# Two-layer trunk: spatial gating, dilated attention, convolutional feed-forward blocks, final norm

A Trainium2 kernel in raw Bass, and a series of changes to it. Each change is traced through the code, then its result is given.

Weights arrive as 784 units of eight 128×128 tiles in a ring of four raw buffers. ACT makes the high float32r part of each unit and the DVE makes the low part, both running ahead of the PE, which multiplies unit by unit and counts `units_done`. Finished pairs of output tiles leave PSUM through an ACT copy into `hc` and a DVE addition into `tsum`. Further ACT, DVE and Pool steps then apply norms, Gelu, gating, the three-tap convolution with Silu, rotary embedding and softmax. Single or double SBUF buffers such as `gu`, `hidden`, `sq`, `QK` and `VT` are shared by successive pairs, blocks or heads, and counting semaphores order the engines; many of the loops are `Fori` loops whose waits use register values.

## The inputs

The reference program's inputs, by name, type and shape:

~~~text
x: float32 [1, 256, 2048]
a_ln: float32 [1, 2048]
a_w_in: float32 [1, 2048, 4096]
a_sgu_ln_g: float32 [1, 2048]
a_sgu_ln_b: float32 [1, 2048]
a_w_s: float32 [1, 16, 128, 128]
a_b_s: float32 [1, 16, 128]
a_w_out: float32 [1, 2048, 2048]
b_ln: float32 [1, 2048]
b_w_qkv: float32 [1, 2048, 9216]
b_w_o: float32 [1, 1024, 2048]
ffn_ln: float32 [2, 2048]
ffn_w_gate: float32 [2, 2048, 5632]
ffn_w_up: float32 [2, 2048, 5632]
ffn_conv_w: float32 [2, 3, 5632]
ffn_conv_b: float32 [2, 5632]
ffn_w_down: float32 [2, 5632, 2048]
final_ln: float32 [2048]
~~~

## The kernel

This version passes the check below. Parts that the changes do not touch are left out, as marked.

~~~python
from contextlib import ExitStack
import numpy as np
import concourse.bass as bass
from concourse import mybir
F32 = mybir.dt.float32
F32R = mybir.dt.float32r
ACT = mybir.ActivationFunctionType
ALU = mybir.AluOpType
AX_X = mybir.AxisListType.X
P = 128
S = 256
D = 2048
KT = D // P
FFN = 5632
FB = FFN // P
HEADS = 8
GROUPS = 3
E = 128
CHUNK = 128
EPS = 1e-6
ROT = E // 4
HALF = ROT // 2
THETA = 500000.0
DILATIONS = ((128, 1), (512, 4), (2048, 16))
MASKED = -1e30
UT = 8
RING = 4
AHEAD = 2
UC = UT * P
U_V = 0
U_U = U_V + KT * KT // UT
U_AO = U_U + KT * KT // UT
U_F0 = U_AO + KT * KT // UT
U_D0 = U_F0 + 2 * FB * KT // UT
U_QKV = U_D0 + KT * FB // UT
HEAD_UNITS = 3 * GROUPS * KT // UT
U_WO = U_QKV + HEADS * HEAD_UNITS
U_F1 = U_WO + KT * HEADS // UT
U_D1 = U_F1 + 2 * FB * KT // UT
UNITS = U_D1 + KT * FB // UT
P_V = 0
P_U = P_V + KT // 2
P_AO = P_U + KT // 2
P_F0 = P_AO + KT // 2
P_D0 = P_F0 + FB
P_WO = P_D0 + KT // 2
P_F1 = P_WO + KT // 2
P_D1 = P_F1 + FB
C_ALN, C_SG, C_SB, C_BLN = 0, KT, 2 * KT, 3 * KT
C_FLN = 4 * KT
C_FIN = 6 * KT
C_CONV = 7 * KT
VECS = C_CONV + 2 * 4 * FB
GAINS = {0: C_ALN, 1: C_FLN, 2: C_BLN, 3: C_FLN + KT}
NORM_PAIRS = KT // 2
def pair_of(j):
    return bass.ds(2 * j, 2)
def one(c):
    return bass.ds(c, 1)
def gx_step(j):
    return 18 + 2 * j if j < NORM_PAIRS - 1 else 34
def wait_pos(eng, semaphore, value):
    if not isinstance(value, int) or value > 0:
        eng.wait_ge(semaphore, value)
Q0 = GROUPS * P
SC = Q0 + GROUPS * S
def trunk(nc, w_stream, x_t, vecs_d, ws_t, bs_row, mask_d, rope_d, out_t):
    with ExitStack() as ctx:
        def sb(name, shape, dt=F32):
            return ctx.enter_context(nc.sbuf_tensor(name, shape, dt))
        def sem(name):
            return ctx.enter_context(nc.semaphore(name))
# ... lines 73 to 77 left out
        X = sb("X", [P, KT, 2 * S], F32R)
# ... lines 79 to 89 left out
        act_g = sb("act_g", [P, S])
        hidden = sb("hidden", [P, S])
        ident = sb("ident", [P, P])
        arena_at = nc.sbuf_base
        arena_bytes = FB * 2 * S * 4
        sb("arena", [P, FB * 2 * S])
        def place(name, at, shape, dt=F32):
            assert at + int(np.prod(shape[1:])) * 4 <= arena_bytes
            return nc.alloc_sbuf_tensor_at(name, shape, dt, offset=arena_at + at)
        hid = place("hid", 0, [P, FB, 2 * S], F32R)
        BLK = S * 4
        V = place("V", 0, [P, KT, S])
        U = place("U", KT * BLK, [P, KT, S])
        GX = place("GX", 2 * KT * BLK, [P, KT, 2 * S], F32R)
        at = 4 * KT * BLK
        WS = place("WS", at, [P, KT, P])
        BS = place("BS", at + 8 * BLK, [P, KT, P])
# ... lines 107 to 111 left out
        OX = place("OX", 0, [P, HEADS, 2 * S], F32R)
        at = HEADS * 2 * BLK
        QK = [place(f"QK{i}", at + i * 6 * BLK, [P, GROUPS, 2, S]) for i in range(2)]
        at += 12 * BLK
        VT = [place(f"VT{i}", at + i * 3 * BLK, [P, GROUPS, 2, P]) for i in range(2)]
# ... lines 117 to 128 left out
        Y = nc.alloc_sbuf_tensor_at("Y", [P, KT, S], F32, offset=x_at)
        acc = [ctx.enter_context(nc.psum_tensor(f"acc{i}", [P, 2, 2 * S], F32)) for i in range(2)]
        sc_ps = ctx.enter_context(nc.psum_tensor("sc_ps", [P, 3, 512], F32))
        sc_flat = sc_ps[:, :, :].rearrange("p b c -> p (b c)")
        misc = ctx.enter_context(nc.psum_tensor("misc", [P, 512], F32))
# ... lines 134 to 151 left out
        hcopied = sem("hcopied")
        pair_summed = sem("pair_summed")
        pair_taken = sem("pair_taken")
        x_hi = sem("x_hi")
        x_ready = sem("x_ready")
        squared = sem("squared")
        ss_clear = sem("ss_clear")
        ss_added = sem("ss_added")
        ms_ready = sem("ms_ready")
        rms_ready = sem("rms_ready")
        rinv_ready = sem("rinv_ready")
        gelued = sem("gelued")
        v_added = sem("v_added")
        mean_ready = sem("mean_ready")
# ... lines 166 to 183 left out
        tap0 = sem("tap0")
        silued = sem("silued")
        hid_made = sem("hid_made")
        hid_hi = sem("hid_hi")
        hid_ready = sem("hid_ready")
        qk_hcopied = sem("qk_hcopied")
        qk_summed = sem("qk_summed")
# ... lines 191 to 200 left out
        vh_ready = sem("vh_ready")
        scored = sem("scored")
        masked = sem("masked")
        maxed = sem("maxed")
        exped = sem("exped")
        rsum_inv = sem("rsum_inv")
        normed = sem("normed")
        p_turned = sem("p_turned")
        pt_ready = sem("pt_ready")
        attended = sem("attended")
        o_hi = sem("o_hi")
        o_ready = sem("o_ready")
        y_ready = sem("y_ready")
        y_done = sem("y_done")
        def vec(c):
            return vecs[:, c:c + 1]
        def over(ap, n):
            return ap[:, None, :].broadcast_to([P, n, S])
# ... lines 219 to 221 left out
            def load(u, q, slot):
                sp.dma_start(raw[slot][:, :], w_stream[u, :, :]).then_inc(raw_landed[slot], 16)
# ... lines 224 to 234 left out
        def _(pool):
# ... lines 236 to 243 left out
            def norm_sums(n, pairs):
                if n:
                    pool.wait_ge(ms_ready, n)
                nc.gpsimd.memset(ssum[:, :], 0.0).then_inc(ss_clear, 1)
                pool.wait_ge(ss_clear, n + 1)
                with pool.Fori(0, pairs) as i:
                    pool.wait_ge(squared, pairs * n + 1 + i)
                    if n:
                        pool.wait_ge(ss_added, pairs * n + i)
                    nc.gpsimd.tensor_tensor(ssum[:, :], ssum[:, :], sq[:, :, :].rearrange("p a b -> p (a b)"),
                                            ALU.add).then_inc(ss_added, 1)
            def first_sums():
                nc.gpsimd.memset(ssum[:, :], 0.0).then_inc(ss_clear, 1)
                pool.wait_ge(ss_clear, 1)
                for i in range(KT // 2):
                    pool.wait_ge(squared, 1 + i)
                    if i:
                        pool.wait_ge(ss_added, i)
                    nc.gpsimd.tensor_tensor(ssum[:, :], ssum[:, :], sq[:, :, :].rearrange("p a b -> p (a b)"),
                                            ALU.add).then_inc(ss_added, 1)
            first_sums()
            pool.wait_ge(ws_landed, 16)
            nc.gpsimd.affine_select(out=WS[:, :, :], in_=WS[:, :, :], compare_op=ALU.is_ge, fill=0.0,
                                    base=0, pattern=[[0, KT], [1, P]], channel_multiplier=-1).then_inc(ws_masked, 1)
            for p in range(KT // 2):
                pool.wait_ge(gelued, p + 1)
                if p:
                    pool.wait_ge(v_added, p)
# ... lines 272 to 283 left out
            for j in range(KT // 2):
                pool.wait_ge(gelued, P_U + j + 1)
                pool.wait_ge(mix_ready, 2 * j + 2)
                nc.gpsimd.tensor_tensor(U[:, 2 * j:2 * j + 2, :], U[:, 2 * j:2 * j + 2, :],
# ... lines 288 to 297 left out
        def _(act):
            def split_step(first, s, rounds=0):
                c = first + s + AHEAD
                slot, q = c % RING, rounds + c // RING
                act.wait_ge(raw_landed[slot], 16 * q + 16)
                wait_pos(act, units_done, RING * rounds + (c + 1 - RING))
                nc.scalar.activation(w_hi[slot][:, :], raw[slot][:, :], ACT.Copy).then_inc(hi_ready, 1)
            def settled():
                act.wait_ge(vecs_landed, 16)
            def high_copy(pair, s, done):
                act.wait_ge(units_done, done)
                nc.scalar.activation(hc[:, :, :], acc[s][:, :, 0:S], ACT.Copy).then_inc(hcopied, 1)
            def square_pair(n, pr):
                nc.scalar.activation(sq[:, :, :], h[:, pair_of(pr), :], ACT.Square).then_inc(squared, 1)
            def norm_pair(n, pr):
                wait_pos(act, ss_added, NORM_PAIRS * n + pr)
                settled()
                for b in range(2):
                    nc.scalar.activation(X[:, 2 * pr + b, 0:S], h[:, 2 * pr + b, :], ACT.Copy,
                                         scale=vecs[:, one(GAINS[n] + 2 * pr + b)]).then_inc(x_hi, 1)
                square_pair(n, pr)
            def rms(n):
                act.wait_ge(ms_ready, n + 1)
                nc.scalar.activation(std[:, :], misc[:, 0:S], ACT.Sqrt, bias=eps[:, :]).then_inc(rms_ready, 1)
            def gelu_evac(pair, pr, stage, s, dst, done):
                if stage == 0:
                    high_copy(pair, s, done)
                if stage == 1:
                    act.wait_ge(pair_taken, pair + 1)
                    settled()
                    nc.scalar.activation(dst[:, pair_of(pr), :], gu[:, :, 2:S + 2], ACT.Gelu_apprx_tanh)\
                        .then_inc(gelued, 1)
            def residual(n, pair, pr, stage, s, done):
                if stage == 0:
                    high_copy(pair, s, done)
                if stage == 1:
                    act.wait_ge(pair_taken, pair + 1)
                    if n < 4:
                        norm_pair(n, pr)
                    else:
                        act.wait_ge(ss_added, NORM_PAIRS * n + pr)
                        for b in range(2):
                            nc.scalar.activation(Y[:, 2 * pr + b, :], h[:, 2 * pr + b, :], ACT.Copy,
                                                 scale=vecs[:, one(C_FIN + 2 * pr + b)]).then_inc(y_ready, 1)
                        square_pair(n, pr)
            def ffn_evac(layer, pair, j, stage, s, done):
                f = FB * layer + j
                cv = C_CONV + 4 * FB * layer
                if stage == 0:
                    high_copy(pair, s, done)
                if stage == 1:
                    act.wait_ge(pair_taken, pair + 1)
                    settled()
                    nc.scalar.activation(conv[:, :], gu[:, 0, 2:S + 2], ACT.Identity,
                                         bias=vecs[:, one(cv + 3 * FB + j)],
                                         scale=vecs[:, one(cv + 2 * FB + j)]).then_inc(tap2, 1)
                if stage == 2:
                    act.wait_ge(tap0, f + 1)
                    nc.scalar.activation(act_g[:, :], conv[:, :], ACT.Silu).then_inc(silued, 1)
                if stage == 3:
                    act.wait_ge(hid_made, f + 1)
                    settled()
                    nc.scalar.activation(hid[:, j, 0:S], hidden[:, :], ACT.Copy).then_inc(hid_hi, 1)
            def ffn(layer, u0, p0, ud, pd):
                rms(1 + 2 * layer)
                with act.Fori(0, FB // 2) as i:
                    for s in range(4, 12):
                        c = s // 4 - 1
                        split_step(u0, s, rounds=2 * i)
                        ffn_evac(layer, p0 + 2 * i + c, 2 * i + c, s % 4, c, u0 + 8 * i + 4 * (c + 1))
                def down(i, s, split):
                    c = s // 11 - 1
                    if split:
                        split_step(ud, s, rounds=11 * i)
                    if c >= 0 and s % 11 < 2:
                        residual(2 + 2 * layer, pd + 4 * i + c, 4 * i + c, s % 11, c % 2, ud + 44 * i + 11 * (c + 1))
                if layer == 0:
                    with act.Fori(0, 2) as i:
                        for s in range(4, 48):
# ... lines 377 to 388 left out
            act.wait_ge(cleared, 5)
            for pr in range(NORM_PAIRS):
                act.wait_ge(x_landed[pr // 2], 16)
                norm_pair(0, pr)
# ... lines 393 to 399 left out
            with act.Fori(0, KT // 4) as i:
                for s in range(4, 12):
                    c = s // 4 - 1
                    split_step(U_V, s, rounds=2 * i)
                    gelu_evac(P_V + 2 * i + c, 2 * i + c, s % 4, c, V, U_V + 8 * i + 4 * (c + 1))
            for k in range(4, KT * KT // UT + 4):
                split_step(U_U, k)
                j = k // 4 - 1
                if j == 6 and k % 4 == 1:
                    act.wait_ge(ln_added, 8)
                gelu_evac(P_U + j, j, k % 4, j % 2, U, U_U + 4 * (j + 1))
                if 5 <= k < 9:
                    c = k - 5
# ... lines 413 to 419 left out
                if 0 <= g < KT:
                    act.wait_ge(vn_turned, g + 1)
                    wait_pos(act, mixed, g - 1)
                    nc.scalar.activation(vt[g % 2][:, :, :].rearrange("p a b -> p (a b)"),
                                         turn_ps[g % 2], ACT.Copy).then_inc(vt_ready, 1)
                for jg in range(NORM_PAIRS):
                    if k == gx_step(jg):
                        act.wait_ge(gated, jg + 1)
# ... lines 428 to 445 left out
                        .then_inc(swapped, 1)
                    nc.scalar.activation(swap[2 * HALF:3 * HALF, :, :], QK[par][0:HALF, g, :, :], ACT.Copy)\
                        .then_inc(swapped, 1)
            def v_evac(h_, g):
                gi = GROUPS * h_ + g
                act.wait_ge(units_done, U_QKV + HEAD_UNITS * h_ + 6 * g + 6)
                act.wait_ge(qk_summed, gi + 1)
                nc.scalar.activation(hc[:, 0, :], acc[1][:, 0, 0:S], ACT.Copy).then_inc(vh_hcopied, 1)
            def v_turn(h_, g, par):
                gi = GROUPS * h_ + g
                act.wait_ge(vh_turned, gi + 1)
                nc.scalar.activation(VT[par][:, g, :, :].rearrange("p a b -> p (a b)"), misc[:, S:2 * S], ACT.Copy)\
                    .then_inc(vh_ready, 1)
            def softmax_exp(h_):
                for t, (a, b, _) in enumerate(score_parts):
                    act.wait_ge(maxed, 2 * h_ + t + 1)
                    nc.scalar.activation(sm[:, a:b], sm[:, a:b], ACT.Exp, bias=nmax[:, t:t + 1],
                                         accum_out=rsum[:, t:t + 1]).then_inc(exped, 1)
            def p_turn(h_):
                act.wait_ge(p_turned, h_ + 1)
                for a, b, c in score_parts:
                    nc.scalar.activation(pt[:, a:b], sc_flat[:, c:c + b - a], ACT.Copy).then_inc(pt_ready, 1)
            def head_out(h_):
                act.wait_ge(attended, h_ + 1)
                settled()
                nc.scalar.activation(OX[:, h_, 0:S], acc[1][:, 1, 0:S], ACT.Copy).then_inc(o_hi, 1)
            def head_step(h_, par, t, before, rounds=0, c0=0):
                split_step(U_QKV + c0, t, rounds=rounds)
                if before and t == 0:
                    v_evac(h_ - 1, 2)
                if before and t == 2:
                    v_turn(h_ - 1, 2, 1 - par)
# ... lines 478 to 514 left out
            rms(4)
        @block.vector
        def _(dve):
            def split_step(first, s, rounds=0):
                c = first + s + AHEAD
                slot = c % RING
                dve.wait_ge(hi_ready, RING * rounds + c + 1)
                nc.vector.tensor_tensor(w_lo[slot][:, :], raw[slot][:, :], w_hi[slot][:, :], ALU.subtract)\
                    .then_inc(lo_ready, 1)
            def sum_pair(pair, s):
                dve.wait_ge(hcopied, pair + 1)
                nc.vector.tensor_tensor(tsum[:, :, :], hc[:, :, :], acc[s][:, :, S:2 * S], ALU.add)\
                    .then_inc(pair_summed, 1)
            def inverse_rms(n):
                dve.wait_ge(rms_ready, n + 1)
                nc.vector.reciprocal(rinv[:, :], std[:, :]).then_inc(rinv_ready, 1)
                dve.wait_ge(rinv_ready, n + 1)
            def x_low(n, pr):
                for b in range(2):
                    dve.wait_ge(x_hi, KT * n + 2 * pr + b + 1)
                    nc.vector.scalar_tensor_tensor(X[:, 2 * pr + b, S:2 * S], h[:, 2 * pr + b, :],
                                                   vecs[:, one(GAINS[n] + 2 * pr + b)], X[:, 2 * pr + b, 0:S],
                                                   ALU.mult, ALU.subtract).then_inc(x_ready, 1)
            def scale_pair(pair, s):
                sum_pair(pair, s)
                dve.wait_ge(pair_summed, pair + 1)
                nc.vector.tensor_tensor(gu[:, :, 2:S + 2], tsum[:, :, :], over(rinv, 2), ALU.mult)\
                    .then_inc(pair_taken, 1)
            def residual(n, pair, pr, stage, s):
                if stage == 0:
                    sum_pair(pair, s)
                    dve.wait_ge(pair_summed, pair + 1)
                    nc.vector.tensor_tensor(h[:, pair_of(pr), :], h[:, pair_of(pr), :], tsum[:, :, :], ALU.add)\
                        .then_inc(pair_taken, 1)
                if stage == 1 and n < 4:
                    x_low(n, pr)
            def ffn_evac(layer, pair, j, stage, s):
                f = FB * layer + j
                cv = C_CONV + 4 * FB * layer
                if stage == 0:
                    scale_pair(pair, s)
                if stage == 1:
                    dve.wait_ge(tap2, f + 1)
                    nc.vector.scalar_tensor_tensor(conv[:, :], gu[:, 0, 1:S + 1], vecs[:, one(cv + FB + j)], conv[:, :],
                                                   ALU.mult, ALU.add).then_inc(tap1, 1)
                    dve.wait_ge(tap1, f + 1)
                    nc.vector.scalar_tensor_tensor(conv[:, :], gu[:, 0, 0:S], vecs[:, one(cv + j)], conv[:, :],
                                                   ALU.mult, ALU.add).then_inc(tap0, 1)
                if stage == 2:
                    dve.wait_ge(silued, f + 1)
                    dve.wait_ge(hid_ready, f + 1)
                    nc.vector.tensor_tensor(hidden[:, :], act_g[:, :], gu[:, 1, 2:S + 2], ALU.mult)\
                        .then_inc(hid_made, 1)
                if stage == 3:
                    dve.wait_ge(hid_hi, f + 1)
                    nc.vector.tensor_tensor(hid[:, j, S:2 * S], hidden[:, :], hid[:, j, 0:S], ALU.subtract)\
                        .then_inc(hid_ready, 1)
            def ffn(layer, u0, p0, ud, pd):
                inverse_rms(1 + 2 * layer)
                with dve.Fori(0, FB // 2) as i:
                    for s in range(4, 12):
                        c = s // 4 - 1
                        split_step(u0, s, rounds=2 * i)
                        ffn_evac(layer, p0 + 2 * i + c, 2 * i + c, s % 4, c)
                def down(i, s, split):
                    c = s // 11 - 1
                    if split:
                        split_step(ud, s, rounds=11 * i)
                    if c >= 0 and s % 11 < 2:
                        residual(2 + 2 * layer, pd + 4 * i + c, 4 * i + c, s % 11, c % 2)
                if layer == 0:
                    with dve.Fori(0, 2) as i:
                        for s in range(4, 48):
                            down(i, s, True)
                else:
                    for i in range(2):
                        for s in range(4, 48):
                            down(i, s, ud + 44 * i + s + AHEAD < UNITS)
            nc.vector.memset(hidden[:, :], 0.0).then_inc(hid_ready, 1)
            dve.wait_ge(vecs_landed, 16)
            for pr in range(NORM_PAIRS):
                x_low(0, pr)
                if pr == 1:
                    split_step(U_V, -2)
                if pr == 5:
                    split_step(U_V, -1)
            for s in range(4):
                split_step(U_V, s)
            inverse_rms(0)
            with dve.Fori(0, KT // 4) as i:
                for s in range(4, 12):
                    c = s // 4 - 1
                    split_step(U_V, s, rounds=2 * i)
                    if s % 4 == 0:
                        scale_pair(P_V + 2 * i + c, c)
            for k in range(4, KT * KT // UT + 4):
                split_step(U_U, k)
                j = k // 4 - 1
                if k % 4 == 0:
                    scale_pair(P_U + j, j % 2)
                if 4 <= k < 8:
                    c = k - 4
                    dve.wait_ge(mean_ready, 1)
                    nc.vector.tensor_tensor(V[:, 4 * c:4 * c + 4, :], V[:, 4 * c:4 * c + 4, :],
                                            over(misc[:, 0:S], 4), ALU.subtract).then_inc(centered, 1)
                if k == 11:
                    dve.wait_ge(ln_std, 1)
                    nc.vector.reciprocal(ln_rinv[:, :], std[:, :]).then_inc(ln_rinv_ready, 1)
                    dve.wait_ge(ln_rinv_ready, 1)
                g = k - 12
                if 0 <= g < KT:
# ... lines 626 to 632 left out
                if 0 <= g < KT:
# ... lines 634 to 636 left out
                    nc.vector.tensor_tensor(V[:, g, :].rearrange("p (n t) -> p n t", n=2),
                                            mix_ps[g % 2].rearrange("p (n t) -> p n t", n=2),
                                            BS[:, g, None, :].broadcast_to([P, 2, P]), ALU.add).then_inc(mix_ready, 1)
                for jg in range(NORM_PAIRS):
                    if k == gx_step(jg):
                        dve.wait_ge(gx_hi, jg + 1)
# ... lines 643 to 647 left out
                    split_step(U_AO, s, rounds=2 * i)
                    residual(1, P_AO + 2 * i + c, 2 * i + c, s % 4, c)
            ffn(0, U_F0, P_F0, U_D0, P_D0)
            def qk_evac(h_, g, stage, par):
                gi = GROUPS * h_ + g
                if stage == 0:
                    dve.wait_ge(qk_hcopied, gi + 1)
                    wait_pos(dve, vh_taken, gi)
                    nc.vector.tensor_tensor(tsum[:, :, :], hc[:, :, :], acc[0][:, :, S:2 * S], ALU.add)\
                        .then_inc(qk_summed, 1)
                    dve.wait_ge(qk_summed, gi + 1)
                    nc.vector.tensor_tensor(QK[par][:, g, :, :], tsum[:, :, :], over(rinv, 2), ALU.mult)\
                        .then_inc(qk_taken, 1)
                if stage == 1:
                    rows = 3 * HALF
                    dve.wait_ge(rope_landed, 16)
                    dve.wait_ge(swapped, 2 * gi + 2)
                    nc.vector.tensor_tensor(swap[0:rows, :, :], swap[0:rows, :, :],
                                            rope[0:rows, 1, None, :].broadcast_to([rows, 2, S]), ALU.mult)\
                        .then_inc(rope_sin, 1)
                    nc.vector.tensor_tensor(QK[par][0:rows, g, :, :], QK[par][0:rows, g, :, :],
                                            rope[0:rows, 0, None, :].broadcast_to([rows, 2, S]), ALU.mult)\
                        .then_inc(rope_cos, 1)
# ... lines 671 to 674 left out
            def v_evac(h_, g):
                gi = GROUPS * h_ + g
                dve.wait_ge(vh_hcopied, gi + 1)
                dve.wait_ge(qk_taken, gi + 1)
                nc.vector.tensor_tensor(tsum[:, 0, :], hc[:, 0, :], acc[1][:, 0, S:2 * S], ALU.add)\
                    .then_inc(vh_summed, 1)
                dve.wait_ge(vh_summed, gi + 1)
                wait_pos(dve, vh_turned, gi)
                nc.vector.tensor_tensor(vrow[:, :], tsum[:, 0, :], rinv[:, :], ALU.mult).then_inc(vh_taken, 1)
            def mask_scores(h_):
                dve.wait_ge(mask_landed, 16)
                dve.wait_ge(scored, h_ + 1)
                for a, b, c in score_parts:
                    nc.vector.scalar_tensor_tensor(sm[:, a:b], sc_flat[:, c:c + b - a], float(E) ** -0.5, mask[:, a:b],
                                                   ALU.mult, ALU.add).then_inc(masked, 1)
                for t, (a, b, _) in enumerate(score_parts):
                    dve.wait_ge(masked, 2 * h_ + t + 1)
                    nc.vector.reduce_max(nmax[:, t:t + 1], sm[:, a:b], AX_X, negate=True).then_inc(maxed, 1)
            def normalize(h_):
                dve.wait_ge(exped, 2 * h_ + 2)
                nc.vector.reciprocal(rrec[:, :], rsum[:, :]).then_inc(rsum_inv, 1)
                dve.wait_ge(rsum_inv, h_ + 1)
                for t, (a, b, _) in enumerate(score_parts):
                    nc.vector.tensor_scalar(sm[:, a:b], sm[:, a:b], rrec[:, t:t + 1], None, ALU.mult)\
                        .then_inc(normed, 1)
            def head_out(h_):
                dve.wait_ge(o_hi, h_ + 1)
                nc.vector.tensor_tensor(OX[:, h_, S:2 * S], acc[1][:, 1, 0:S], OX[:, h_, 0:S], ALU.subtract)\
                    .then_inc(o_ready, 1)
            def head_step(h_, par, t, before, rounds=0, c0=0):
                split_step(U_QKV + c0, t, rounds=rounds)
# ... lines 706 to 747 left out
        def _(pe):
            def multiply(u, slot, tiles, needs=None):
                pe.wait_ge(lo_ready, u + 1)
                for n, (bank, moving, kt, first, last) in enumerate(tiles):
                    if needs:
                        needs(kt)
                    hi = w_hi[slot][:, n * P:(n + 1) * P]
                    lo = w_lo[slot][:, n * P:(n + 1) * P]
                    if not last:
                        nc.tensor.matmul(bank, hi, moving[:, kt, :], start=first, stop=False)
                        op = nc.tensor.matmul(bank[:, S:2 * S], lo, moving[:, kt, 0:S], start=False, stop=False)
                    else:
                        nc.tensor.matmul(bank[:, S:2 * S], lo, moving[:, kt, 0:S], start=False, stop=False)
                        op = nc.tensor.matmul(bank, hi, moving[:, kt, :], start=False, stop=True)
                op.then_inc(units_done, 1)
            def tiles_of(pair_set, moving, k_tiles, n):
                at = [n * UT + t for t in range(UT)]
                return [(acc[pair_set][:, a // k_tiles, :], moving, a % k_tiles, a % k_tiles == 0,
                         a % k_tiles == k_tiles - 1) for a in at]
            def two_pairs(u, pair, moving, k_tiles, needs=None, after=None):
                per = 2 * k_tiles // UT
                for n in range(2 * per):
                    if n % per == 0:
                        wait_pos(pe, pair_summed, pair + n // per - 1)
                    multiply(u + n, n % RING, tiles_of(n // per, moving, k_tiles, n % per),
                             needs if n < k_tiles // UT else None)
                    if after:
                        after(n)
            def mean_square(n):
                pe.wait_ge(ss_added, NORM_PAIRS * (n + 1))
                for b in range(2):
                    op = nc.tensor.matmul(misc[:, 0:S], mean_w[:, :], ssum[:, b * S:(b + 1) * S],
                                          start=(b == 0), stop=(b == 1))
                op.then_inc(ms_ready, 1)
            def normed_ready(n):
                return lambda kt: pe.wait_ge(x_ready, KT * n + kt + 1)
            def product(u0, p0, pairs, moving, k_tiles, needs, n=None):
                two_pairs(u0, p0, moving, k_tiles, needs, (lambda k: mean_square(n) if k == 2 else None)
                          if n is not None else None)
                per = 4 * k_tiles // UT
                with pe.Fori(1, pairs // 2) as i:
                    two_pairs(u0 + per * i, p0 + 2 * i, moving, k_tiles)
            def down(layer, ud, pd):
                with pe.Fori(0, 2) as i:
                    pe.wait_ge(hid_ready, FB * (layer + 1))
                    for c in range(4):
                        wait_pos(pe, pair_summed, pd + 4 * i + c - 1)
                        for n in range(11):
                            def needs(kt, c=c, n=n):
                                if c == 0 and n < 6 and kt == FB - 1:
                                    pe.wait_ge(hid_ready, FB * (layer + 1) + 1)
                            multiply(ud + 44 * i + 11 * c + n, (11 * c + n) % RING, tiles_of(c % 2, hid, FB, n), needs)
            pe.wait_ge(cleared, 5)
            pe.wait_ge(ident_set, 1)
            product(U_V, P_V, KT // 2, X, KT, normed_ready(0), 0)
            for k in range(KT * KT // UT):
                if k % 4 == 0:
                    pe.wait_ge(pair_summed, P_U + k // 4 - 1)
                multiply(U_U + k, k % RING, tiles_of(k // 4 % 2, X, KT, k % 4))
                if k == 2:
                    pe.wait_ge(v_added, KT // 2)
                    for b in range(2):
# ... lines 810 to 833 left out
            def gx_needed(kt):
                if kt % 2 == 0:
                    pe.wait_ge(gx_ready, kt // 2 + 1)
            product(U_AO, P_AO, KT // 2, GX, KT, gx_needed)
            product(U_F0, P_F0, FB, X, KT, normed_ready(1), 1)
            down(0, U_D0, P_D0)
            def v_turn(h_, g):
                gi = GROUPS * h_ + g
                pe.wait_ge(vh_taken, gi + 1)
                wait_pos(pe, vh_ready, gi)
                for n in range(2):
                    op = nc.tensor.transpose(misc[:, S + P * n:S + P * (n + 1)], vrow[:, P * n:P * (n + 1)], ident[:, :])
                op.then_inc(vh_turned, 1)
            def scores(h_, par):
                pe.wait_ge(roped, GROUPS * (h_ + 1))
                for g in range(GROUPS):
                    q, k = QK[par][:, g, 0, :], QK[par][:, g, 1, :]
                    nc.tensor.matmul(sc_flat[:, P * g:P * (g + 1)], q[:, 0:P], k[:, 0:P], start=True, stop=True)
                    op = nc.tensor.matmul(sc_flat[:, Q1 + S * g:Q1 + S * (g + 1)], q[:, P:S], k, start=True, stop=True)
                op.then_inc(scored, 1)
            def p_turn(h_):
                pe.wait_ge(normed, 2 * h_ + 2)
                for a, b, c in score_parts:
                    for n in range((b - a) // P):
                        op = nc.tensor.transpose(sc_flat[:, c + P * n:c + P * (n + 1)], sm[:, a + P * n:a + P * (n + 1)],
                                                 ident[:, :])
                op.then_inc(p_turned, 1)
            def attend(h_, par):
                pe.wait_ge(pt_ready, 2 * h_ + 2)
                pe.wait_ge(vh_ready, GROUPS * (h_ + 1))
                for g in range(GROUPS):
                    nc.tensor.matmul(acc[1][:, 1, 0:P], VT[par][:, g, 0, :], pt[:, P * g:P * (g + 1)],
                                     start=(g == 0), stop=(g == GROUPS - 1))
                for g in range(GROUPS):
                    for n in range(2):
                        c = Q0 + S * g + P * n
                        op = nc.tensor.matmul(acc[1][:, 1, P:S], VT[par][:, g, n, :], pt[:, c:c + P],
                                              start=(g == 0 and n == 0), stop=(g == GROUPS - 1 and n == 1))
                op.then_inc(attended, 1)
            def head(h_, par, before, u, needs=None, first=False):
                for t in range(HEAD_UNITS):
                    g, b = t // 6, t % 6 // 2
# ... lines 876 to 895 left out
                    if before and t == 12:
                        attend(h_ - 1, 1 - par)
            pe.wait_ge(pair_summed, P_WO)
            head(0, 0, False, U_QKV, normed_ready(2), first=True)
            with pe.Fori(0, 3) as i:
# ... lines 901 to 908 left out
            pe.wait_ge(vh_summed, GROUPS * HEADS)
            pe.wait_ge(o_ready, HEADS)
            product(U_WO, P_WO, KT // 2, OX, HEADS, None)
            product(U_F1, P_F1, FB, X, KT, normed_ready(3), 3)
            down(1, U_D1, P_D1)
            mean_square(4)
def blocks(w):
    k, n = w.shape
    return w.reshape(k // P, P, n // P, P).transpose(2, 0, 1, 3)
def head_order():
    first, second, rest = list(range(HALF)), list(range(HALF, ROT)), list(range(ROT, E))
    return first + rest[:HALF] + second + rest[HALF:]
def stream(a_w_in, a_w_out, b_w_qkv, b_w_o, gate, up, down):
    w_in = blocks(a_w_in)
    ffn = [np.stack([blocks(g), blocks(u)], 1) for g, u in zip(gate, up)]
    qkv = b_w_qkv.reshape(D, 3, GROUPS, HEADS, E).transpose(3, 2, 1, 0, 4)
    qk = qkv[:, :, 0:2][..., np.array(head_order())]
    qkv = np.concatenate([qk, qkv[:, :, 2:]], 2)
    parts = [w_in[KT:], w_in[:KT], blocks(a_w_out), ffn[0], blocks(down[0]),
             qkv.reshape(-1, P, E), blocks(b_w_o), ffn[1], blocks(down[1])]
    tiles = np.concatenate([p.reshape(-1, P, P) for p in parts])
    return np.ascontiguousarray(tiles.reshape(UNITS, UT, P, P).transpose(0, 2, 1, 3)).reshape(UNITS, P, UC)
def columns(v):
    return v.reshape(-1, P).T
def rope_table():
    inv = np.float32(THETA) ** (-np.arange(0, ROT, 2, dtype=np.float32) / np.float32(ROT))
    ang = (np.arange(S, dtype=np.float32)[:, None] * inv[None, :].astype(np.float32)).T
    table = np.zeros((P, 2, S), np.float32)
    table[:, 0] = 1.0
    table[0:HALF, 0] = table[2 * HALF:3 * HALF, 0] = np.cos(ang)
    table[0:HALF, 1] = -np.sin(ang)
    table[2 * HALF:3 * HALF, 1] = np.sin(ang)
    return table
def mask_table():
    out = []
    for qt in range(2):
        for window, dilation in DILATIONS:
            dist = (P * qt + np.arange(P))[:, None] - np.arange(P * (qt + 1))[None, :]
            seen = (dist >= 0) & (dist <= window) & (dist % dilation == 0)
            out.append(np.where(seen, np.float32(0), np.float32(MASKED)))
    return np.concatenate(out, 1).astype(np.float32)
def kernel(x, a_ln, a_w_in, a_sgu_ln_g, a_sgu_ln_b, a_w_s, a_b_s, a_w_out, b_ln, b_w_qkv, b_w_o,
# ... lines 951 to 953 left out
    f = np.asarray
    conv = [columns(v) for layer in range(2) for v in (*f(ffn_conv_w)[layer], f(ffn_conv_b)[layer])]
    arrays = {
        "w_stream": stream(f(a_w_in)[0], f(a_w_out)[0], f(b_w_qkv)[0], f(b_w_o)[0],
# ... lines 958 to 968 left out
    args = [nc.dram_tensor(name, a.shape, F32, kind="ExternalInput").ap() for name, a in arrays.items()]
    out_t = nc.dram_tensor("out_t", (P, KT, S), F32, kind="ExternalOutput").ap()
# ... lines 971 to 975 left out
~~~

## The check

Each version is built for the chip and then run in the instruction-level simulator with its race detector on. The run must end, and the outputs must be finite and agree with the reference within bounds. A version can fail by a data race (a PSUM bank conflict among them), a semaphore race, a deadlock, NaN or inf, wrong values, a read of memory that it has not written, or a refusal by the build. The simulator fills memory that was never written with NaN and refuses most reads of bytes that still belong to an earlier tile.

## Change 1, to the kernel above

~~~diff
--- before.py
+++ after.py
@@ -656,6 +656,8 @@
                     nc.vector.tensor_tensor(tsum[:, :, :], hc[:, :, :], acc[0][:, :, S:2 * S], ALU.add)\
                         .then_inc(qk_summed, 1)
                     dve.wait_ge(qk_summed, gi + 1)
+                    if g == 0:
+                        wait_pos(dve, scored, h_ - 1)
                     nc.vector.tensor_tensor(QK[par][:, g, :, :], tsum[:, :, :], over(rinv, 2), ALU.mult)\
                         .then_inc(qk_taken, 1)
                 if stage == 1:
@@ -684,6 +686,7 @@
             def mask_scores(h_):
                 dve.wait_ge(mask_landed, 16)
                 dve.wait_ge(scored, h_ + 1)
+                wait_pos(dve, p_turned, h_)
                 for a, b, c in score_parts:
                     nc.vector.scalar_tensor_tensor(sm[:, a:b], sc_flat[:, c:c + b - a], float(E) ** -0.5, mask[:, a:b],
                                                    ALU.mult, ALU.add).then_inc(masked, 1)
@@ -789,7 +792,7 @@
                     two_pairs(u0 + per * i, p0 + 2 * i, moving, k_tiles)
             def down(layer, ud, pd):
                 with pe.Fori(0, 2) as i:
-                    pe.wait_ge(hid_ready, FB * (layer + 1))
+                    pe.wait_ge(hid_ready, FB * (layer + 1) - 1)
                     for c in range(4):
                         wait_pos(pe, pair_summed, pd + 4 * i + c - 1)
                         for n in range(11):
~~~

The change adds a `scored` wait before `qk_evac` writes `QK[par]` and a `p_turned` wait before `mask_scores` writes `sm`, and lowers by one the `hid_ready` count with which the PE's `down` starts. Two things are to be checked: whether block `FB - 2` of `hid` is complete before `down` multiplies by it, and whether the added waits ask only for counts already on their way.

With the memset of `hidden` counted, block `j` brings `hid_ready` to `FB * layer + j + 2`, so the new wait of 43 in layer 0 covers blocks 0 to 41. `tiles_of` first reads block 42 in unit `n = 5`, behind `pe.wait_ge(lo_ready, u + 1)`. The DVE splits unit `ud + 5` at `i = 21`, `s = 11`, since 8·21 + 11 + `AHEAD` is 176 + 5. One step earlier, stage 2 of block 43 passed `dve.wait_ge(hid_ready, f + 1)`, a wait for 44, the count of block 42. That block is therefore complete. Block 43 keeps its wait for 45, and layer 1 shifts each `hid_ready` count by 44.

At `g == 0`, `wait_pos(dve, vh_taken, gi)` implies that all 18 units of head `h_ - 1` are done. `attend(h_ - 2)` stood at `t == 12` there, and its `pt_ready` wait follows `scored` at `h_ - 1`.

`scores(h_)` needs `roped` for group 2, made from units `t` = 12 to 15, so it stands behind `attend(h_ - 1)`. That call's `pt_ready` wait follows `p_turned` at `h_`. Both added waits are already met when reached.

Verdict: it passes the check.

Result: the version passed the check.

## Change 2, to the kernel above

~~~diff
--- before.py
+++ after.py
@@ -353,6 +353,7 @@
                                          scale=vecs[:, one(cv + 2 * FB + j)]).then_inc(tap2, 1)
                 if stage == 2:
                     act.wait_ge(tap0, f + 1)
+                    wait_pos(act, hid_made, f)
                     nc.scalar.activation(act_g[:, :], conv[:, :], ACT.Silu).then_inc(silued, 1)
                 if stage == 3:
                     act.wait_ge(hid_made, f + 1)
@@ -454,6 +455,8 @@
             def v_turn(h_, g, par):
                 gi = GROUPS * h_ + g
                 act.wait_ge(vh_turned, gi + 1)
+                if g == 0:
+                    wait_pos(act, attended, h_ - 1)
                 nc.scalar.activation(VT[par][:, g, :, :].rearrange("p a b -> p (a b)"), misc[:, S:2 * S], ACT.Copy)\
                     .then_inc(vh_ready, 1)
             def softmax_exp(h_):
~~~

The change adds a wait on `hid_made` before the Silu that writes `act_g`, and a wait on `attended` before the first `v_turn` copy of a head writes `VT[par]`. Two things are to be checked: whether `hid_made` reaches `f` without needing that Silu, and whether `attended` reaches `h_ - 1` without needing the `VT[par]` copy that waits for it.

`hid_made` rises once per block, on the DVE multiply of stage 2. Count `f` is the multiply of block `f - 1`, which waits for `silued` at `f`, the Silu of block `f - 1`, and for `hid_ready` at `f`, which the memset and blocks 0 to `f - 2` supply. On ACT, stage 3 of block `f - 1` stands ahead of stage 2 of block `f`: `s = 7` before `s = 10`, or `s = 11` before the next pass's `s = 6`. That stage 3 already executes `act.wait_ge(hid_made, f + 1)` with its own index, a wait for `f`. The Silu's new wait is met on arrival; for `f` = 0 it compares with 0.

`attended` at `h_ - 1` is the end of `attend(h_ - 2)`, which waits for `pt_ready` at `2 * h_ - 2` and `vh_ready` at `3 * h_ - 3`. The waiting copy makes `vh_ready` `3 * h_ + 1`, so it is not among them. `attend(h_ - 2)` stands at `t == 12` of head `h_ - 1`. The preceding `vh_turned` wait leads back to ACT's `v_evac` wait, six units into head `h_`. The PE has passed that `attend`, so no circle forms.

Verdict: it passes the check.

Result: the version passed the check.

## Change 3, to the kernel above

~~~diff
--- before.py
+++ after.py
@@ -535,9 +535,10 @@
                     nc.vector.scalar_tensor_tensor(X[:, 2 * pr + b, S:2 * S], h[:, 2 * pr + b, :],
                                                    vecs[:, one(GAINS[n] + 2 * pr + b)], X[:, 2 * pr + b, 0:S],
                                                    ALU.mult, ALU.subtract).then_inc(x_ready, 1)
-            def scale_pair(pair, s):
+            def scale_pair(pair, s, in_use, uses):
                 sum_pair(pair, s)
                 dve.wait_ge(pair_summed, pair + 1)
+                wait_pos(dve, in_use, uses)
                 nc.vector.tensor_tensor(gu[:, :, 2:S + 2], tsum[:, :, :], over(rinv, 2), ALU.mult)\
                     .then_inc(pair_taken, 1)
             def residual(n, pair, pr, stage, s):
@@ -552,7 +553,7 @@
                 f = FB * layer + j
                 cv = C_CONV + 4 * FB * layer
                 if stage == 0:
-                    scale_pair(pair, s)
+                    scale_pair(pair, s, hid_made, f)
                 if stage == 1:
                     dve.wait_ge(tap2, f + 1)
                     nc.vector.scalar_tensor_tensor(conv[:, :], gu[:, 0, 1:S + 1], vecs[:, one(cv + FB + j)], conv[:, :],
@@ -562,7 +563,7 @@
                                                    ALU.mult, ALU.add).then_inc(tap0, 1)
                 if stage == 2:
                     dve.wait_ge(silued, f + 1)
-                    dve.wait_ge(hid_ready, f + 1)
+                    wait_pos(dve, hid_ready, f)
                     nc.vector.tensor_tensor(hidden[:, :], act_g[:, :], gu[:, 1, 2:S + 2], ALU.mult)\
                         .then_inc(hid_made, 1)
                 if stage == 3:
@@ -590,7 +591,6 @@
                     for i in range(2):
                         for s in range(4, 48):
                             down(i, s, ud + 44 * i + s + AHEAD < UNITS)
-            nc.vector.memset(hidden[:, :], 0.0).then_inc(hid_ready, 1)
             dve.wait_ge(vecs_landed, 16)
             for pr in range(NORM_PAIRS):
                 x_low(0, pr)
@@ -606,12 +606,12 @@
                     c = s // 4 - 1
                     split_step(U_V, s, rounds=2 * i)
                     if s % 4 == 0:
-                        scale_pair(P_V + 2 * i + c, c)
+                        scale_pair(P_V + 2 * i + c, c, gelued, P_V + 2 * i + c)
             for k in range(4, KT * KT // UT + 4):
                 split_step(U_U, k)
                 j = k // 4 - 1
                 if k % 4 == 0:
-                    scale_pair(P_U + j, j % 2)
+                    scale_pair(P_U + j, j % 2, gelued, P_U + j)
                 if 4 <= k < 8:
                     c = k - 4
                     dve.wait_ge(mean_ready, 1)
~~~

The change removes the memset of `hidden` that gave `hid_ready` its first count, lowers the DVE's `hid_ready` wait by one, and makes `scale_pair` wait on `gelued` or `hid_made` before writing `gu`. Two things are to be checked: whether each `scale_pair` wait names the count that frees `gu`, and whether every `hid_ready` count awaited in the PE's `down` is reached when needed.

`gelued` rises once per pair, so a wait for `pair` means ACT has read `gu` for every earlier pair, with `P_V` = 0 and `P_U` = 8. `hid_made` at `f` means the multiply of block `f - 1` has read `gu[:, 1, ...]`; its `silued` wait stands behind the three taps from `gu[:, 0, ...]`. These waits name the right counts.

Without the memset, block `j` of layer 0 brings `hid_ready` to `j + 1`, yet `down` still waits for 44 before unit `U_D0` = 272. That count now belongs to block 43, whose stage 3 is at `i = 21`, `s = 11` on the DVE. At `s = 10` the DVE splits unit 96 + 168 + 10 + 2 = 276 and needs `hi_ready` at 277. ACT's copy of unit 276 needs `units_done` at 276 + 1 - 4 = 273, which is unit 272. The PE holds unit 272 until `hid_ready` is 44, while blocks 0 to 42 give 43. The circle closes.

`needs` holds a second fault: it asks for 45, while layer 0 supplies 44. It sits in unit 277, behind the wait where the PE already stops.

Verdict: it deadlocks.

Result: the version deadlocked.

~~~text
DeadlockException: Deadlock detected!
simulate(): machine quiescent with 7 timeline(s) still parked — deadlock:
  Core 0: PE waits for DVE, DVE waits for ACT, ACT waits for PE.
  The program has branches, so an instruction said to be still to come may never run.
  Core 0: PE is stuck at I-10579 (FusedRegOps, just before kernel.py:757): hid_ready (Sem156) is 43 and must be >= 44. DVE I-3332 (TensorTensor, kernel.py:571) adds 1 on each pass of its loop, and DVE is stuck in that loop at I-3381; 3 more instructions would add to it.
  Core 0: DVE is stuck at I-3381 (TensorTensor, kernel.py:522): hi_ready (Sem114) is 276 and must be >= 277. ACT I-901 (Activation, kernel.py:304) adds 1 on each pass of its loop, and ACT is stuck in that loop at I-996; 217 more instructions would add to it.
[cut]
~~~

## Change 4, on top of change 1

This one passes the check and is taken as given; later changes start from it.

~~~diff
--- before.py
+++ after.py
@@ -306,6 +306,7 @@
                 act.wait_ge(vecs_landed, 16)
             def high_copy(pair, s, done):
                 act.wait_ge(units_done, done)
+                wait_pos(act, pair_summed, pair)
                 nc.scalar.activation(hc[:, :, :], acc[s][:, :, 0:S], ACT.Copy).then_inc(hcopied, 1)
             def square_pair(n, pr):
                 nc.scalar.activation(sq[:, :, :], h[:, pair_of(pr), :], ACT.Square).then_inc(squared, 1)
@@ -347,12 +348,14 @@
                     high_copy(pair, s, done)
                 if stage == 1:
                     act.wait_ge(pair_taken, pair + 1)
+                    wait_pos(act, silued, f)
                     settled()
                     nc.scalar.activation(conv[:, :], gu[:, 0, 2:S + 2], ACT.Identity,
                                          bias=vecs[:, one(cv + 3 * FB + j)],
                                          scale=vecs[:, one(cv + 2 * FB + j)]).then_inc(tap2, 1)
                 if stage == 2:
                     act.wait_ge(tap0, f + 1)
+                    wait_pos(act, hid_made, f)
                     nc.scalar.activation(act_g[:, :], conv[:, :], ACT.Silu).then_inc(silued, 1)
                 if stage == 3:
                     act.wait_ge(hid_made, f + 1)
@@ -454,6 +457,8 @@
             def v_turn(h_, g, par):
                 gi = GROUPS * h_ + g
                 act.wait_ge(vh_turned, gi + 1)
+                if g == 0:
+                    wait_pos(act, attended, h_ - 1)
                 nc.scalar.activation(VT[par][:, g, :, :].rearrange("p a b -> p (a b)"), misc[:, S:2 * S], ACT.Copy)\
                     .then_inc(vh_ready, 1)
             def softmax_exp(h_):
@@ -463,6 +468,7 @@
                                          accum_out=rsum[:, t:t + 1]).then_inc(exped, 1)
             def p_turn(h_):
                 act.wait_ge(p_turned, h_ + 1)
+                wait_pos(act, attended, h_)
                 for a, b, c in score_parts:
                     nc.scalar.activation(pt[:, a:b], sc_flat[:, c:c + b - a], ACT.Copy).then_inc(pt_ready, 1)
             def head_out(h_):
@@ -523,6 +529,7 @@
                     .then_inc(lo_ready, 1)
             def sum_pair(pair, s):
                 dve.wait_ge(hcopied, pair + 1)
+                wait_pos(dve, pair_taken, pair)
                 nc.vector.tensor_tensor(tsum[:, :, :], hc[:, :, :], acc[s][:, :, S:2 * S], ALU.add)\
                     .then_inc(pair_summed, 1)
             def inverse_rms(n):
@@ -535,9 +542,10 @@
                     nc.vector.scalar_tensor_tensor(X[:, 2 * pr + b, S:2 * S], h[:, 2 * pr + b, :],
                                                    vecs[:, one(GAINS[n] + 2 * pr + b)], X[:, 2 * pr + b, 0:S],
                                                    ALU.mult, ALU.subtract).then_inc(x_ready, 1)
-            def scale_pair(pair, s):
+            def scale_pair(pair, s, in_use, uses):
                 sum_pair(pair, s)
                 dve.wait_ge(pair_summed, pair + 1)
+                wait_pos(dve, in_use, uses)
                 nc.vector.tensor_tensor(gu[:, :, 2:S + 2], tsum[:, :, :], over(rinv, 2), ALU.mult)\
                     .then_inc(pair_taken, 1)
             def residual(n, pair, pr, stage, s):
@@ -552,7 +560,7 @@
                 f = FB * layer + j
                 cv = C_CONV + 4 * FB * layer
                 if stage == 0:
-                    scale_pair(pair, s)
+                    scale_pair(pair, s, hid_made, f)
                 if stage == 1:
                     dve.wait_ge(tap2, f + 1)
                     nc.vector.scalar_tensor_tensor(conv[:, :], gu[:, 0, 1:S + 1], vecs[:, one(cv + FB + j)], conv[:, :],
@@ -562,7 +570,7 @@
                                                    ALU.mult, ALU.add).then_inc(tap0, 1)
                 if stage == 2:
                     dve.wait_ge(silued, f + 1)
-                    dve.wait_ge(hid_ready, f + 1)
+                    wait_pos(dve, hid_ready, f)
                     nc.vector.tensor_tensor(hidden[:, :], act_g[:, :], gu[:, 1, 2:S + 2], ALU.mult)\
                         .then_inc(hid_made, 1)
                 if stage == 3:
@@ -590,7 +598,6 @@
                     for i in range(2):
                         for s in range(4, 48):
                             down(i, s, ud + 44 * i + s + AHEAD < UNITS)
-            nc.vector.memset(hidden[:, :], 0.0).then_inc(hid_ready, 1)
             dve.wait_ge(vecs_landed, 16)
             for pr in range(NORM_PAIRS):
                 x_low(0, pr)
@@ -606,12 +613,12 @@
                     c = s // 4 - 1
                     split_step(U_V, s, rounds=2 * i)
                     if s % 4 == 0:
-                        scale_pair(P_V + 2 * i + c, c)
+                        scale_pair(P_V + 2 * i + c, c, gelued, P_V + 2 * i + c)
             for k in range(4, KT * KT // UT + 4):
                 split_step(U_U, k)
                 j = k // 4 - 1
                 if k % 4 == 0:
-                    scale_pair(P_U + j, j % 2)
+                    scale_pair(P_U + j, j % 2, gelued, P_U + j)
                 if 4 <= k < 8:
                     c = k - 4
                     dve.wait_ge(mean_ready, 1)
@@ -798,7 +805,7 @@
                         for n in range(11):
                             def needs(kt, c=c, n=n):
                                 if c == 0 and n < 6 and kt == FB - 1:
-                                    pe.wait_ge(hid_ready, FB * (layer + 1) + 1)
+                                    pe.wait_ge(hid_ready, FB * (layer + 1))
                             multiply(ud + 44 * i + 11 * c + n, (11 * c + n) % RING, tiles_of(c % 2, hid, FB, n), needs)
             pe.wait_ge(cleared, 5)
             pe.wait_ge(ident_set, 1)
@@ -849,6 +856,7 @@
                 op.then_inc(vh_turned, 1)
             def scores(h_, par):
                 pe.wait_ge(roped, GROUPS * (h_ + 1))
+                wait_pos(pe, pt_ready, 2 * h_)
                 for g in range(GROUPS):
                     q, k = QK[par][:, g, 0, :], QK[par][:, g, 1, :]
                     nc.tensor.matmul(sc_flat[:, P * g:P * (g + 1)], q[:, 0:P], k[:, 0:P], start=True, stop=True)
@@ -864,6 +872,7 @@
             def attend(h_, par):
                 pe.wait_ge(pt_ready, 2 * h_ + 2)
                 pe.wait_ge(vh_ready, GROUPS * (h_ + 1))
+                wait_pos(pe, o_ready, h_)
                 for g in range(GROUPS):
                     nc.tensor.matmul(acc[1][:, 1, 0:P], VT[par][:, g, 0, :], pt[:, P * g:P * (g + 1)],
                                      start=(g == 0), stop=(g == GROUPS - 1))
~~~

## Change 5, on top of change 4

~~~diff
--- before.py
+++ after.py
@@ -355,7 +355,6 @@
                                          scale=vecs[:, one(cv + 2 * FB + j)]).then_inc(tap2, 1)
                 if stage == 2:
                     act.wait_ge(tap0, f + 1)
-                    wait_pos(act, hid_made, f)
                     nc.scalar.activation(act_g[:, :], conv[:, :], ACT.Silu).then_inc(silued, 1)
                 if stage == 3:
                     act.wait_ge(hid_made, f + 1)
@@ -457,8 +456,6 @@
             def v_turn(h_, g, par):
                 gi = GROUPS * h_ + g
                 act.wait_ge(vh_turned, gi + 1)
-                if g == 0:
-                    wait_pos(act, attended, h_ - 1)
                 nc.scalar.activation(VT[par][:, g, :, :].rearrange("p a b -> p (a b)"), misc[:, S:2 * S], ACT.Copy)\
                     .then_inc(vh_ready, 1)
             def softmax_exp(h_):
~~~

The change removes the `hid_made` wait before the Silu that writes `act_g`, and the `attended` wait before the first `v_turn` copy of a head writes `VT[par]`. Two things are to be checked: whether the remaining waits keep `act_g` intact until the DVE has multiplied it into `hidden`, and whether they keep `VT[par]` intact until `attend` of two heads earlier has finished.

`act_g` is written by the Silu of block `f` and read by the DVE multiply into `hidden`, which brings `hid_made` to `f + 1`. Before the next Silu, ACT runs stage 3 of the same block, and that begins with `act.wait_ge(hid_made, f + 1)`. Within a pass stage 3 is at `s = 7` and the next Silu at `s = 10`; across passes they are at `s = 11` and `s = 6`. Between layers, stage 3 of block 43 waits for 44 before the Silu of `f` = 44. The multiply has therefore read `act_g` before every overwrite.

`VT` has two sets, so the copy for head `h_` overwrites what `attend(h_ - 2)` reads. That call stands at `t == 12` of head `h_ - 1`. The copy keeps `act.wait_ge(vh_turned, gi + 1)`. At `g == 0` this follows `vh_taken`, `vh_hcopied`, and ACT's wait for `units_done` at `U_QKV + 18 * h_ + 6`, six units into head `h_`. The Trainium skill's page "TensorE: Matmul & The Clock Gate" states that matmuls start and complete in program order, so `attend(h_ - 2)` has finished reading.

Verdict: it passes the check.

Result: the version passed the check.
